# A change to a kernel

A Trainium2 kernel in raw Bass. Each change is traced through the code before it is run; then its result is given, and at the end why.

## The inputs

From the reference program:

~~~python
D_MODEL = 1024
BATCH = 1
SEQ = 512
DEPTH = 2
DEC_BATCH = 8
DEC_SEQ = 16
PAST_LEN = 128
CHUNK = 64
N_A = DEPTH // 2
N_B = DEPTH - N_A
GLA_HEADS = 4
GLA_DK = D_MODEL // 2 // GLA_HEADS
GLA_DV = D_MODEL // GLA_HEADS
GLA_RANK = 16
GLA_TAU = 16.0
GLA_BLOCK = 16
QK_W = GLA_HEADS * GLA_DK
V_W = GLA_HEADS * GLA_DV
GLA_IN = 2 * QK_W + 2 * V_W + GLA_RANK
ATT_HEADS = 16
ATT_KV_HEADS = 2
ATT_GROUP = ATT_HEADS // ATT_KV_HEADS
HEAD_DIM = D_MODEL // ATT_HEADS
KV_W = ATT_KV_HEADS * HEAD_DIM
WINDOW = 128
D_FF = 2816
CONV_W = 3
EPS = 1e-6
kernel_name = 'yoco_gla_swa_sink_convffn_stream_step'
_drawn_inputs = setup_inputs
def setup_inputs(seed: int = 0) -> dict:
    key = jax.random.key(seed)
    ks = jax.random.split(key, 32)
    f32 = jnp.float32
    def nrm(k, shape, scale=1.0):
        return jax.random.normal(k, shape, f32) * scale
    win_rows = min(WINDOW, PAST_LEN)
    return {
        'x_prompt': nrm(ks[0], (BATCH, SEQ, D_MODEL)),
        'x_sample': nrm(ks[1], (DEC_BATCH, DEC_SEQ, D_MODEL)),
        'state_gla': nrm(ks[2], (N_A, DEC_BATCH, GLA_HEADS, GLA_DK, GLA_DV)),
        'cache_k': nrm(ks[3], (DEC_BATCH, win_rows, ATT_KV_HEADS, HEAD_DIM)),
        'cache_v': nrm(ks[4], (DEC_BATCH, win_rows, ATT_KV_HEADS, HEAD_DIM)),
        'state_ffn_conv': nrm(ks[5], (DEPTH, DEC_BATCH, CONV_W - 1, 2 * D_FF)),
        'norm_mix': 1.0 + nrm(ks[6], (DEPTH, D_MODEL), 0.05),
        'norm_ffn': 1.0 + nrm(ks[7], (DEPTH, D_MODEL), 0.05),
        'norm_kv': 1.0 + nrm(ks[8], (D_MODEL,), 0.05),
        'norm_final': 1.0 + nrm(ks[9], (D_MODEL,), 0.05),
        'gla_w_in': nrm(ks[10], (N_A, D_MODEL, GLA_IN), D_MODEL ** -0.5),
        'gla_w_g2': nrm(ks[11], (N_A, GLA_RANK, QK_W), GLA_RANK ** -0.5),
        'gla_b_g2': nrm(ks[12], (N_A, QK_W), 0.1),
        'gla_g_onorm': 1.0 + nrm(ks[13], (N_A, GLA_DV), 0.05),
        'gla_w_out': nrm(ks[14], (N_A, V_W, D_MODEL), V_W ** -0.5),
        'w_kv': nrm(ks[15], (D_MODEL, 2 * KV_W), D_MODEL ** -0.5),
        'att_w_q': nrm(ks[16], (N_B, D_MODEL, ATT_HEADS * HEAD_DIM), D_MODEL ** -0.5),
        'att_sinks': nrm(ks[17], (N_B, ATT_HEADS), 1.0),
        'att_w_o': nrm(ks[18], (N_B, ATT_HEADS * HEAD_DIM, D_MODEL), (ATT_HEADS * HEAD_DIM) ** -0.5),
        'ffn_w_up': nrm(ks[19], (DEPTH, D_MODEL, 2 * D_FF), D_MODEL ** -0.5),
        'ffn_conv_w': nrm(ks[20], (DEPTH, CONV_W, 2 * D_FF), CONV_W ** -0.5),
        'ffn_conv_b': nrm(ks[21], (DEPTH, 2 * D_FF), 0.02),
        'ffn_w_down': nrm(ks[22], (DEPTH, D_FF, D_MODEL), D_FF ** -0.5),
    }
def setup_inputs(seed=0):
    import zlib
    import numpy as np
    out = dict(_drawn_inputs(seed))
    spreads = {}
    factors = {'att_sinks': 8.0, 'ffn_conv_b': 2.986}
    for name, (base, spread) in spreads.items():
        noise = np.random.default_rng([zlib.crc32(name.encode()), seed]).standard_normal(out[name].shape)
        drawn = base * np.exp(spread * noise) if base else spread * noise
        out[name] = __import__('jax').numpy.asarray(drawn.astype(out[name].dtype))
    for name, factor in factors.items():
        out[name] = (out[name] * factor).astype(out[name].dtype)
    return out
~~~

## The kernel

This version passes the check below. Parts that the changes do not touch are left out, as marked.

~~~python
from contextlib import ExitStack
import concourse.bass as bass
from concourse import mybir
ALU = mybir.AluOpType
ACT = mybir.ActivationFunctionType
AX = mybir.AxisListType
F32 = mybir.dt.float32
F32R = mybir.dt.float32r
BF16 = mybir.dt.bfloat16
D = 1024
SEQ = 512
NS, SL = 8, 16
T = SEQ + NS * SL
KT = D // 128
TT = T // 128
HALF = T // 2
H, DK, DV, RANK = 4, 128, 256, 16
# ... lines 18 to 24 left out
NH, HD, KVH, WIN, CH = 16, 64, 2, 128, 64
EPS = 1e-6
def build(nc, A, O):
    ctx = ExitStack()
    with ctx:
# ... lines 30 to 37 left out
        def sb(name, shape, dt=F32):
# ... lines 39 to 45 left out
        def sem(name):
            return ctx.enter_context(nc.semaphore(name))
        x_area, xs_area = area(4 * KT * T), area(8 * KT * T)
        X = at("x_res", [128, KT, T], F32, x_area)
        XH = at("x_hi", [128, KT, T], F32R, xs_area)
        XL = at("x_lo", [128, KT, T], F32R, xs_area + 4 * KT * T)
        WRAW = sb("w_raw", [128, 2, KT, 256])
        DRAW_AREA = top[0]
        DRAW = sb("d_raw", [128, 2, D])
        WH = sb("w_hi", [128, 4, KT, 128], F32R)
        WL = sb("w_lo", [128, 4, KT, 128], F32R)
# ... lines 57 to 60 left out
        ident = sb("ident", [128, 128])
        ones = sb("ones", [128, 128])
        RB = sb("rstd_cols", [128, T])
        RT = sb("rstd_rows", [128, TT])
        ss_area = area(4 * T)
        SS = at("sum_sq", [128, T], F32, ss_area)
        NVEC = 54
        NW = sb("vectors", [128, NVEC])
        CWT = sb("conv_taps", [128, 4, 2 * FT])
# ... lines 70 to 77 left out
        SSH = sb("head_sq", [128, 20])
        RH = sb("head_rstd", [128, 20])
        EO = sb("even_odd", [128, 2])
        HB = sb("head_bands", [128, NH])
        SKB = sb("sinks_by_head", [128, NH])
# ... lines 83 to 92 left out
        XIN = at("x_in", [128, TT, D], F32, e_area + 4 * KT * T)
        AB = at("gate_tail", [128, H, T], F32, e_area + 6 * KT * T)
        NRAW = at("vectors_raw", [NVEC, 128], F32, e_area)
        SQ = at("squares", [128, 2, T], F32, e_area + 12 * KT * T - 8 * T)
        GLS = at("gate_low", [128, T], F32, d_area)
        G2 = at("gate_up", [128, H * DK], F32, d_area + 4 * T)
# ... lines 99 to 122 left out
        def fb(name, shape, dt=F32):
# ... lines 124 to 142 left out
        QZ = at("q_0_q", [128, NS, KVH, 2, 4, SL], F32, e_area + 18432)
        KCT = at("seq_keys_cols", [128, KVH, NS, WIN + SL], F32, e_area + 26624)
# ... lines 145 to 147 left out
        VN = at("v_new", [SL, NS, KVH, 2, HD], F32, d_area + 6144)
        VCD = at("cache_v", [128, NS, KVH, 2, HD], F32, DRAW_AREA)
        VS = at("v_0_v_shifted", [128, TT - 1, KVH, 3 * HD], F32, k_area)
        NFB = at("norm_final_rows", [128, D], F32, xs_area + 4 * KT * T)
        FSQ = at("final_squares", [128, D], F32, e_area + 12 * KT * T - 8 * T)
        YO = at("y_rows", [128, TT, D], F32, xs_area)
# ... lines 154 to 160 stand in the diff
        full = sem("full")
        free = sem("free")
        hi_done = sem("hi_done")
        lo_done = sem("lo_done")
        dhi = sem("dhi")
        dlo = sem("dlo")
        xh_done = sem("xh_done")
        xl_done = sem("xl_done")
        sq_done = sem("sq_done")
        ss_done = sem("ss_done")
        rt_sq = sem("rt_sq")
        rstd = sem("rstd")
        s_spill = sem("s_spill")
        s_g2 = sem("s_g2")
# ... lines 175 to 225 left out
        s_out = sem("s_out")
        s_sink = sem("s_sink")
# ... lines 228 to 244 left out
        a_oh = sem("a_oh")
        a_ol = sem("a_ol")
        T_GL, T_KQ, T_VR, T_WO = 0, 2, 10, 26
# ... lines 248 to 261 stand in the diff
        U_Q, U_KT, U_KC = U_KV + 4, U_KV + 8, U_KV + 10
        U_AO = U_KC + 6
        U_F = [U_WO + KT, U_AO + KT]
        U_Y = U_F[1] + FFN_UNITS
        XF = [KT, 4 * KT]
# ... lines 267 to 273 stand in the diff
        SC_B, TR_B, O_B, ST_B, VR_B = 2, 3, 5, (4, 6, 7), (0, 1)
        def group_end(n):
            if n < 0:
# ... lines 277 to 280 left out
        V_MIX, V_FFN, V_KV, V_FIN, V_ON, V_BG = 0, 16, 32, 40, 48, 50
        def unit(u, n=HALF):
            return PS[:, 2 * (u % 4):2 * (u % 4) + 2, 0:n]
        def halves(ap):
            return ap.rearrange("p (a b) -> p a b", a=2)
        def f32(ap):
            return ap.bitcast(F32)
        def round_tile(act, n0, i=0, inc=1):
            p0 = n0 // 2
            act.wait_ge(s_raw[p0 % 2], 16 * (p0 // 2 + 1) + 16 * i)
            half = (n0 % 2) * 128
            act.activation(WH[:, n0 % 4, :, :], WRAW[:, p0 % 2, :, half:half + 128],
                           ACT.Copy).then_inc(hi_done, inc)
        def rest_tile(v, n0, i=0, inc=1):
            p0 = n0 // 2
            half = (n0 % 2) * 128
            v.wait_ge(hi_done, n0 + 1 + 4 * i)
            v.tensor_tensor(WL[:, n0 % 4, :, :], WRAW[:, p0 % 2, :, half:half + 128],
                            f32(WH[:, n0 % 4, :, :]), ALU.subtract).then_inc(lo_done, inc)
        def fm_tile(pe, n0, u0, i=0, wstep=4, ustep=4, fresh=None, beside=None):
            pe.wait_ge(lo_done, n0 + 1 + wstep * i)
            if u0 >= 4:
                pe.wait_ge(free, u0 - 3 + ustep * i)
            for k in range(KT):
                if fresh is not None:
                    pe.wait_ge(xl_done, fresh + k + 1)
                for a, (w, x) in enumerate(((WH, XH), (WH, XL), (WL, XH))):
                    for f in range(2):
                        mm = pe.matmul(PS[:, 2 * (u0 % 4) + f, 0:HALF], w[:, n0 % 4, k, :],
                                       x[:, k, f * HALF:(f + 1) * HALF],
                                       start=(k == 0 and a == 0), stop=(k == KT - 1 and a == 2))
            if beside is not None:
                mm = beside()
            mm.then_inc(full, 1)
        def fm_half(pe, n0, u0, f):
            for k in range(KT):
                for a, (w, x) in enumerate(((WH, XH), (WH, XL), (WL, XH))):
                    mm = pe.matmul(PS[:, 2 * (u0 % 4) + f, 0:HALF], w[:, n0 % 4, k, :],
                                   x[:, k, f * HALF:(f + 1) * HALF],
                                   start=(k == 0 and a == 0), stop=(k == KT - 1 and a == 2))
            return mm
        def tm_unit(pe, n0, u0, groups, i=0, fresh=None):
            pe.wait_ge(lo_done, n0 + 2 + 4 * i)
            pe.wait_ge(free, u0 - 3 + 8 * i)
            for f, t in enumerate(groups):
                for k in range(KT):
                    if fresh is not None:
                        pe.wait_ge(xl_done, fresh + k + 1)
                    for a, (x, w) in enumerate(((XH, WH), (XH, WL), (XL, WH))):
                        mm = pe.matmul(PS[:, 2 * (u0 % 4) + f, 0:256], x[:, k, 128 * t:128 * t + 128],
                                       w[:, n0 % 4:n0 % 4 + 2, k, :],
# ... lines 332 to 347 stand in the diff
        def load_table(act, f):
            if tables[0]:
                act.wait_ge(s_table, tables[0])
            act.activation(TBL[:, :], eps[:, 0:1], f).then_inc(s_table, 1)
            tables[0] += 1
# ... lines 353 to 378 stand in the diff
            v.wait_ge(xh_done, base + k + 1)
# ... lines 380 to 388 stand in the diff
            for j in range(KT):
                add_x(v, j, u0 + j)
                if j < KT - 1:
                    rest_tile(v, n0 + 4 + j)
            for k in range(KT):
                if k == 2:
                    rest_tile(v, n0 + 4 + KT - 1)
                rest_x(v, k, vec, base)
        def square_and_resplit(act, n0, u0, norm, vec):
            for j in range(KT - 1):
                act.wait_ge(full, u0 + j + 1)
                round_tile(act, n0 + 4 + j)
                act.wait_ge(free, u0 + j + 1)
                square_x(act, j, norm)
            act.wait_ge(full, u0 + KT)
            for k in range(KT):
                if k == 2:
                    round_tile(act, n0 + 4 + KT - 1)
                if k == 4:
                    act.wait_ge(free, u0 + KT)
                    square_x(act, KT - 1, norm)
                if k == KT - 1:
# ... lines 411 to 422 stand in the diff
            v.wait_ge(full, u0 + 1 + ustep * i)
            v.tensor_tensor(halves(X[:, m, :]), halves(X[:, m, :]), unit(u0), ALU.add).then_inc(free, inc)
# ... lines 425 to 431 left out
        def ffn_pe(pe, L):
            t0, u0 = T_F[L], U_F[L]
# ... lines 434 to 495 left out
            for q, ns in enumerate(TAILS):
                u = u0 + FFN_UNITS - 2 + q
                pe.wait_ge(free, u - 3)
                for j, n in enumerate(ns):
                    mm = pe.transpose(PS[0:72, 2 * (u % 4) + j // 4, 128 * (j % 4):128 * (j % 4) + 128],
                                      TLC[:, n, :, :].rearrange("p a b -> p (a b)"), ident[:, :])
                mm.then_inc(full, 1)
        def ffn_dve(v, L, last, nextvec, nextx):
            t0, u0 = T_F[L], U_F[L]
# ... lines 505 to 511 stand in the diff
                    inc = 1
                v.wait_ge(full, w + 1 + 12 * i)
# ... lines 514 to 519 left out
                nb = SEQ - HALF
                v.tensor_tensor(UB[:, j, 2:2 + HALF], PS[:, b, 0:HALF], RB[:, 0:HALF], ALU.mult)
                v.tensor_tensor(UB[:, j, 2 + HALF:2 + SEQ], PS[:, b + 1, 0:nb], RB[:, HALF:SEQ], ALU.mult)
                v.tensor_tensor(UB[:, j, SEQ + 2:CW].rearrange("p (s c) -> p s c", s=NS)[:, :, 2:2 + SL],
                                PS[:, b + 1, nb:HALF].rearrange("p (s c) -> p s c", s=NS),
                                RB[:, SEQ:T].rearrange("p (s c) -> p s c", s=NS), ALU.mult).then_inc(free, inc)
            def tile_col(j, i0, i):
                return (FT if j >= 2 else 0) + j % 2 + 2 * i0 + 2 * i
            def conv_taps(j, i0, i):
# ... lines 529 to 531 left out
                v.scalar_tensor_tensor(out=CB[:, j, :], in0=UB[:, j, 1:1 + CC], scalar=CWT[:, 1, bass.ds(c, 1)],
                                       in1=CB[:, j, :], op0=ALU.mult, op1=ALU.add).then_inc(conv, 1)
                v.wait_ge(conv, 2 * n + 1 + 8 * i)
                v.scalar_tensor_tensor(out=CB[:, j, :], in0=UB[:, j, 2:2 + CC], scalar=CWT[:, 2, bass.ds(c, 1)],
                                       in1=CB[:, j, :], op0=ALU.mult, op1=ALU.add).then_inc(conv, 1)
            def gate(j, i0, i):
# ... lines 538 to 543 left out
                v.tensor_tensor(Y[:, j, SEQ:T].rearrange("p (s c) -> p s c", s=NS), a, b, ALU.mult).then_inc(y_done, 1)
            def rest_y(j, i0, i):
                n = 2 * (NIT * L + i0) + j
                v.wait_ge(yh, n + 1 + 2 * i)
                v.tensor_tensor(YL[:, j, :], Y[:, j, :], f32(YH[:, j, :]), ALU.subtract).then_inc(yl, 1)
            def rest_down(c, i0, i):
                v.wait_ge(dhi, 4 * (NIT * L + i0) + c + 1 + 4 * i)
                v.tensor_tensor(DL[:, :, 256 * c:256 * c + 256], DRAW[:, :, 256 * c:256 * c + 256],
                                f32(DH[:, :, 256 * c:256 * c + 256]), ALU.subtract).then_inc(dlo, 1)
# ... lines 553 to 621 left out
        def ffn_act(act, L, last, nextvec, nextnorm):
            t0, u0 = T_F[L], U_F[L]
            def tap0(j, i0, i, w):
                c = (FT if j >= 2 else 0) + j % 2 + 2 * i0 + 2 * i
                act.wait_ge(free, w + 1 + 12 * i)
                act.activation(CB[:, j, :], UB[:, j, 0:CC], ACT.Identity, scale=CWT[:, 0, bass.ds(c, 1)],
                               bias=CWT[:, 3, bass.ds(c, 1)]).then_inc(t0_done, 1)
# ... lines 629 to 631 left out
            def round_y(j, i0, i):
                act.wait_ge(y_done, 2 * (NIT * L + i0) + j + 1 + 2 * i)
                act.activation(YH[:, j, :], Y[:, j, :], ACT.Copy).then_inc(yh, 1)
            def round_down(c, i0, i):
                act.activation(DH[:, :, 256 * c:256 * c + 256], DRAW[:, :, 256 * c:256 * c + 256],
                               ACT.Copy).then_inc(dhi, 1)
            def step(i0, i, first=False, ahead=True):
# ... lines 639 to 642 left out
                def tile_ahead(j, w):
                    if ahead:
                        act.wait_ge(full, w + 1 + 12 * i)
                        round_tile(act, t0 + 4 * i0 + j + 4, i)
# ... lines 647 to 649 left out
                            round_y(0, i0, i)
                        tile_ahead(j, u0 + b + u)
                        tap0(j, i0, i, u0 + b + u)
# ... lines 653 to 659 stand in the diff
                    tap0(j, i0, i, w)
                do_silu(1, i0, i)
                if final:
# ... lines 663 to 704 left out
        def conv_loads(sp, L):
# ... lines 706 to 708 left out
            sp.dma_start(CRAW[:, 0:3, :], A["ffn_conv_w"][L].rearrange("c (t p) -> t c p", p=128)).then_inc(s_str, 16)
            sp.dma_start(CRAW[:, 3, :], A["ffn_conv_b"][L].rearrange("(t p) -> t p", p=128)).then_inc(s_str, 16)
        def tail_stores(sp, L):
            sp.wait_ge(free, U_F[L] + FFN_UNITS)
# ... lines 713 to 719 left out
        def ffn_sp(sp, L):
            t0 = T_F[L]
            def step(i0, i):
                for q in range(2):
                    p0 = t0 // 2 + 2 * i0 + q
                    sp.wait_ge(lo_done, 2 * p0 - 2 + 4 * i)
                    src = A["ffn_w_up"][L].rearrange("(k p) n -> p k n", p=128)
                    sp.dma_start(WRAW[:, p0 % 2, :, :], src[:, :, bass.ds(q * DFF + 256 * i0 + 256 * i, 256)])\
                        .then_inc(s_raw[p0 % 2], 16)
# ... lines 729 to 736 left out
        def later_piece(sp, p):
            w, c = later[p]
            sp.wait_ge(lo_done, 2 * p - 2)
            sp.dma_start(WRAW[:, p % 2, :, :], w.rearrange("(k p) n -> p k n", p=128)[:, :, c:c + 256])\
                .then_inc(s_raw[p % 2], 16)
        def att_sp(sp):
# ... lines 743 to 748 left out
            for dup in range(2):
                for g in range(KVH):
                    sp.dma_start(KCR[:, :, g, dup, :], A["cache_k"][:, :, g, :].rearrange("s k d -> k s d")).then_inc(s_cache, 16)
            later_piece(sp, T_AQ // 2 + 2)
            sp.wait_ge(free, U_Q)
            sp.dma_start(VS[0:CH, :], VZ[CH:128, :]).then_inc(s_vs, 16)
            sp.dma_start(VS[CH:128, 0:TT - 2], VZ[0:CH, 1:TT - 1]).then_inc(s_vs, 16)
            for dup in range(2):
                for g in range(KVH):
                    sp.dma_start(VCD[:, :, g, dup, :], A["cache_v"][:, :, g, :].rearrange("s k d -> k s d")).then_inc(s_vn, 16)
            for p in range(T_AQ // 2 + 3, T_AO // 2 + 1):
                later_piece(sp, p)
            for s in range(NS):
                sp.dma_start(VN[:, s], V4[SL * s:SL * s + SL]).then_inc(s_vn, 16)
            for p in range(T_AO // 2 + 1, T_AO // 2 + 2):
                later_piece(sp, p)
            for s in range(NS):
                r = slice(SL * s, SL * s + SL)
                sp.dma_start(O["k_s"][s, WIN - SL:WIN], KD[r, TT - 1, :, 0, :]).then_inc(s_out, 16)
                sp.dma_start(O["v_s"][s, WIN - SL:WIN], V4[r, :, 0, :]).then_inc(s_out, 16)
            sp.dma_start(O["k_p"][0], KD[:, TT - 2, :, 0, :]).then_inc(s_out, 16)
            sp.dma_start(O["v_p"][0], VZ[:, TT - 2, :, 0:HD]).then_inc(s_out, 16)
# ... lines 771 to 773 left out
            sp.wait_ge(s_out, 16 * N_OUT)
# ... lines 775 to 780 left out
        N_OUT = 2 + 2 * NS + 2
        def stat_bank(j):
            return 2 * ((U_KV + j) % 4) + 1
# ... lines 784 to 790 stand in the diff
            mm.then_inc(s_stat, 1)
            pe.wait_ge(free, U_KV)
            for f in range(2):
                mm = pe.matmul(PS[:, stat_bank(1 + 2 * f), 0:HALF], ones[:, :], SS[:, f * HALF:(f + 1) * HALF],
# ... lines 795 to 798 left out
            fm_tile(pe, T_AQ, U_Q, fresh=3 * KT)
            for j in range(1, 4):
                fm_tile(pe, T_AQ + j, u_q(j))
# ... lines 802 to 878 left out
            for n in range(NATT + 3):
                if n < NATT:
                    scores(n)
                if n == NATT + 1:
                    pe.wait_ge(lo_done, T_AO + 1)
                    pe.wait_ge(a_ex, NATT - 1)
                    pe.wait_ge(a_ol, 4 * HALF // CH)
# ... lines 886 to 925 left out
        def att_dve(v):
            v.wait_ge(rt_sq, RC[2] + 1)
            v.reciprocal(RT[:, :], RT[:, :]).then_inc(rstd, 1)
            v.wait_ge(rstd, RC[2] + 1)
            v.wait_ge(azero, 5)
            for j, groups in enumerate(TMU):
# ... lines 932 to 936 left out
                if j == 1:
                    v.wait_ge(rt_sq, RC[2] + 2)
# ... lines 939 to 949 left out
            for half in range(2):
                rows = slice(CH * half, CH * half + CH)
# ... lines 952 to 979 left out
            def maxima(n):
# ... lines 981 to 984 left out
                v.tensor_reduce(NM[:, b, :], sc, AX.X, ALU.max).then_inc(a_chain, 1)
# ... lines 986 to 989 left out
                v.tensor_scalar(NM[:, b, :], NM[:, b, :], -1.0, None, ALU.mult).then_inc(a_nm, 1)
            def normalise(n):
                b = n % 2
                v.wait_ge(a_ex, n + 1)
                v.tensor_tensor(ES[:, b, :], ES[:, b, :], SE[:, b, :], ALU.add).then_inc(a_sum, 1)
                v.wait_ge(a_sum, 2 * n + 1)
                v.reciprocal(ES[:, b, :], ES[:, b, :]).then_inc(a_sum, 1)
# ... lines 997 to 1027 left out
        def att_act(act):
            load_table(act, ACT.Sqrt)
            act.wait_ge(s_stat, 1)
            act.activation(RT[:, :], PS[:, stat_bank(0), 0:TT], ACT.Sqrt, bias=eps[:, 0:1], scale=1.0 / D).then_inc(rt_sq, 1)
            act.wait_ge(s_stat, 2)
            for f in range(2):
                mm = act.activation(RB[:, f * HALF:(f + 1) * HALF], PS[:, stat_bank(1 + 2 * f), 0:HALF], ACT.Sqrt,
                                    bias=eps[:, 0:1], scale=1.0 / D)
            mm.then_inc(rt_sq, 1)
# ... lines 1037 to 1054 left out
            def to_sbuf(n):
# ... lines 1056 to 1061 left out
                if parts[-1] == CH:
                    w = 128 * len(parts)
                    k = 128 if len(parts) == 2 else CH
                    act.activation(o[0:k, :, 0:w], i_[0:k, :, 0:w], ACT.Copy).then_inc(a_pt, 1)
# ... lines 1066 to 1097 left out
        def final_act(act):
            load_table(act, ACT.Sqrt)
            for t in range(TT):
# ... lines 1101 to 1104 left out
                act.activation(FSQ[:, :], rows_unit(u), ACT.Square, accum_out=SSF[:, t:t + 1]).then_inc(ysq, 1)
                act.wait_ge(ysq, t + 1)
                act.activation(RT[:, t:t + 1], SSF[:, t:t + 1], ACT.Sqrt, bias=eps[:, 0:1], scale=1.0 / D).then_inc(rt_sq, 1)
        def rows_unit(u):
            return PS[:, 2 * (u % 4):2 * (u % 4) + 2, :].rearrange("p b c -> p (b c)")
        def final_dve(v):
            v.wait_ge(s_nfb, 16)
            for t in range(TT):
                u = U_Y + t
                v.wait_ge(rt_sq, RC[4] + t + 1)
                v.reciprocal(RT[:, t:t + 1], RT[:, t:t + 1]).then_inc(rstd, 1)
                v.wait_ge(rstd, RC[4] + t + 1)
                v.scalar_tensor_tensor(out=YO[:, t, :], in0=rows_unit(u), scalar=RT[:, t:t + 1], in1=NFB[:, :],
                                       op0=ALU.mult, op1=ALU.mult).then_inc(free, 1)
        def final_sp(sp):
            yp = O["y_p"][0].rearrange("(t p) d -> p t d", p=128)
            ys = O["y_s"].rearrange("s l d -> (s l) d")
            sp.wait_ge(full, U_F[1] + fu(NIT - 1) + 12)
            sp.dma_start(NFB[:, :], A["norm_final"].rearrange("(o n) -> o n", o=1).to_broadcast([128, D])).then_inc(s_nfb, 16)
            for t in range(TT):
                sp.wait_ge(free, U_Y + t + 1)
                sp.dma_start(yp[:, t, :] if t < TT - 1 else ys, YO[:, t, :]).then_inc(s_y, 16)
                if t < 4:
                    tail_store(sp, 1, t)
# ... lines 1129 to 1156 stand in the diff
                w, c = pieces[p]
                sp.wait_ge(lo_done, 2 * p - 2)
                sp.dma_start(WRAW[:, p % 2, :, :], w.rearrange("(k p) n -> p k n", p=128)[:, :, c:c + 256])\
                    .then_inc(s_raw[p % 2], 16)
            def state_in(h):
                if h:
                    sp.wait_ge(s_sout, 16 * h)
                sp.dma_start(S0[:, :, :], A["state_gla"][0, :, h].rearrange("s p d -> p s d")).then_inc(s_s0, 16)
            def state_out(h):
                sp.wait_ge(st_done, 8 * h + 4)
                sp.dma_start(O["gla_s"][0, :, h].rearrange("s p d -> p s d"), S0[:, :, :]).then_inc(s_sout, 16)
            def last_state_out(h):
                sp.wait_ge(st_done, 8 * h + 8)
                sp.dma_start(O["gla_p"][0, 0, h], ST[:, :]).then_inc(s_pout, 16)
# ... lines 1171 to 1176 stand in the diff
            piece(p_vr + 5)
            for h in range(H):
                state_out(h)
# ... lines 1180 to 1187 left out
            sp.dma_start(X[:, :, :], XSP).then_inc(s_xback, 16)
            piece(T_WO // 2 + 3)
            sp.wait_ge(full, U_WO)
            conv_loads(sp, 0)
# ... lines 1192 to 1214 stand in the diff
            pool.affine_select(out=HB[:, :], in_=HB[:, :], compare_op=ALU.is_ge, fill=0.0, base=0,
                               pattern=bands, channel_multiplier=1).then_inc(azero, 1)
            pool.wait_ge(azero, 2)
# ... lines 1218 to 1224 stand in the diff
            m0 = MASK[:, 0, :].rearrange("p (b r) -> p b r", r=BLK)
            views = [(m0, 128 // BLK, BLK)]
            for l in range(1, 4):
# ... lines 1228 to 1233 left out
            for l, (v, ns, w) in enumerate(views):
# ... lines 1235 to 1244 left out
            pool.wait_ge(full, U_Z + 4)
# ... lines 1246 to 1256 left out
            clear_sums(pool, 1)
            for k in range(KT):
                add_squares(pool, k, 1)
        NMASK = 1 + 4 + 4 + 4
# ... lines 1261 to 1281 stand in the diff
            pe.wait_ge(s_g2, 16)
            for h in range(H):
# ... lines 1284 to 1291 stand in the diff
                vr_group(pe, m)
            gla_pe(pe)
            pe.wait_ge(att, STEPS)
# ... lines 1295 to 1297 left out
            for n, (g, p) in enumerate(OT_PARTS):
# ... lines 1299 to 1305 left out
                for kt in range(4 * p, 4 * p + 4):
                    mm = pe.transpose(PS[:, 2 * ((U_OT + g) % 4) + p, 128 * (kt % 4):128 * (kt % 4) + 128],
                                      RS[:, g, 128 * kt:128 * kt + 128], ident[:, :])
                mm.then_inc(full if p else ot_part, 1)
            pe.wait_ge(lo_done, T_WO + 1)
# ... lines 1311 to 1313 left out
            fm_half(pe, T_WO, U_WO, 1).then_inc(full, 1)
            for j in range(1, 4):
                fm_tile(pe, T_WO + j, U_WO + j)
# ... lines 1317 to 1344 stand in the diff
                for j in range(4):
                    v.wait_ge(full, U_KQ + j + 1 + 4 * i)
                    v.tensor_tensor(halves(kq_view(i, j)), unit(U_KQ + j), halves(RB[:, :]), ALU.mult)\
# ... lines 1348 to 1355 stand in the diff
            v.memset(M16[:, 0:T:BLK], 0.0).then_inc(dve, 1)
            v.memset(M128[:, 0:SEQ:128], 0.0).then_inc(dve, 1)
            v.memset(M128[:, SEQ:T:SL], 0.0).then_inc(dve, 1)
            for h in range(H):
                v.wait_ge(full, U_Z + h + 1)
                v.wait_ge(s_mn, h + 1)
                v.tensor_scalar(halves(LA[:, h, :]), unit(U_Z + h), NW[:, V_BG + h:V_BG + h + 1], 0.0,
                                ALU.add, ALU.min).then_inc(free, 1)
# ... lines 1364 to 1367 left out
            v.tensor_tensor(LA[:, :, :], LA[:, :, :], AB[:, :, :], ALU.subtract).then_inc(s_la, 1)
# ... lines 1369 to 1402 left out
        def head_root(act, h):
            c = slice(TT * h, TT * h + TT)
            act.wait_ge(osq, TT * (h + 1))
            act.activation(RH[:, c], SSH[:, c], ACT.Sqrt, scale=1.0 / DV, bias=eps[:, 1:2]).then_inc(rt_h, 1)
        def head_inverse(v, h):
            c = slice(TT * h, TT * h + TT)
            v.wait_ge(rt_h, 2 * h + 1)
            v.reciprocal(RH[:, c], RH[:, c]).then_inc(rt_h, 1)
        def scale_head(e, h, g):
            r_, n = RS[:, g, DV * h:DV * h + DV], RH[:, TT * h + g:TT * h + g + 1]
            if h == H - 1:
                return e.tensor_scalar(r_, r_, n, None, ALU.mult)
            return e.activation(r_, r_, ACT.Copy, scale=n)
        OT_PARTS = [(g, p) for p in range(2) for g in range(4)] + [(TT - 1, 0), (TT - 1, 1)]
        def ot_views(g, p, e):
            i_ = PS[:, 2 * ((U_OT + g) % 4) + p, :].rearrange("p (c e q) -> p c e q", c=2, e=2)[:, :, e, :]
# ... lines 1419 to 1435 stand in the diff
                for j in range(4):
                    act.wait_ge(full, U_KQ + j + 1 + 4 * i)
                    round_tile(act, T_KQ + 4 + j, i)
            for h in range(H):
                act.wait_ge(full, U_Z + h + 1)
                act.activation(halves(AB[:, h, :]), unit(U_Z + h), ACT.Abs, bias=NW[:, V_BG + h:V_BG + h + 1])\
                    .then_inc(s_mn, 1)
            act.wait_ge(s_mn, H)
            act.activation(AB[:, :, :], AB[:, :, :], ACT.Exp, scale=-1.0).then_inc(s_mn, 1)
            act.wait_ge(s_mn, H + 1)
            act.activation(AB[:, :, :], AB[:, :, :], ACT.Ln, bias=1.0).then_inc(s_mn, 1)
# ... lines 1447 to 1473 left out
        def vr_group(pe, m):
            n0 = T_VR + 2 * (m // TT)
            t = GO[m % TT]
            pe.wait_ge(lo_done, n0 + 2)
# ... lines 1478 to 1486 left out
        def vr_evict(e, m):
# ... lines 1488 to 1490 left out
            if is_v:
                e.tensor_scalar(V[:, t, DV * (h % 2):DV * (h % 2) + DV], i_, r, None, ALU.mult).then_inc(v_free, 1)
            elif h == 0:
                e.tensor_scalar(RS[:, t, 0:DV], i_, r, None, ALU.mult).then_inc(r_free, 1)
            else:
                e.activation(RS[:, t, DV * h:DV * h + DV], i_, ACT.Copy, scale=r).then_inc(r_free, 1)
# ... lines 1497 to 1501 left out
        def gla_pe(pe):
            pe.wait_ge(s_mask, NMASK)
            def scores(n):
# ... lines 1505 to 1514 left out
                pe.transpose(PS[:, TR_B, 0:128], kr(s)[:, 128 * g:128 * g + 128], ident[:, :]).then_inc(tr_full, 1)
# ... lines 1516 to 1570 left out
        def gla_sums(v, h):
# ... lines 1572 to 1575 left out
            v.tensor_tensor_scan(B16[:, :], M16[:, :], LA[:, h, :], 0.0, ALU.mult, ALU.add).then_inc(cum, 1)
            v.tensor_tensor_scan(B128[:, :], M128[:, :], LA[:, h, :], 0.0, ALU.mult, ALU.add).then_inc(cum, 1)
# ... lines 1578 to 1736 left out
        def gla_act(act):
            def keys(n):
# ... lines 1739 to 1741 left out
                if GO[n % TT] == TT - 1:
                    act.activation(KTK[:, 2 * (n % 2), :], PS[:, TR_B, 0:128], ACT.Copy, scale=EO[:, 0:1])
                    act.activation(KTK[:, 2 * (n % 2) + 1, :], PS[:, TR_B, 0:128], ACT.Copy,
                                   scale=EO[:, 1:2]).then_inc(kt_done, 1)
# ... lines 1746 to 1831 left out
def kernel(**inputs):
# ... lines 1833 to 1836 left out
    arrays, A, O = {}, {}, {}
    for name in INPUTS:
        a = np.ascontiguousarray(inputs[name])
        arrays[f"in_{name}_dram"] = a
        A[name] = nc.dram_tensor(f"in_{name}_dram", a.shape, mybir.dt.from_np(a.dtype), kind="ExternalInput").ap()
    for i, (name, shape) in enumerate(OUTPUTS):
        O[name] = nc.dram_tensor(f"out_{i}_dram", shape, F32, kind="ExternalOutput").ap()
# ... lines 1844 to 1846 left out
~~~

## The check

Each version is built for the chip and then run in the instruction-level simulator with its race detector on. The run must end, and the outputs must be finite and agree with the reference within bounds. A version can fail by a data race, a semaphore race, a deadlock, NaN or inf, wrong values, a read of memory that it has not written, or a refusal by the build. The simulator fills memory that was never written with NaN and refuses most reads of bytes that still belong to an earlier tile.

## Change 1, to the kernel above

~~~diff
--- before.py
+++ after.py
@@ -154,7 +154,8 @@
         PS = ctx.enter_context(nc.psum_tensor("ps", [128, 8, 512], F32))
         XSP = nc.dram_tensor("x_spill", [128, KT, T], F32, kind="Internal").ap()
         s_const = sem("s_const")
-        s_xin = sem("s_xin")
+        s_xin = [[sem(f"s_xin{t}_half{f}") for t in range(TT)] for f in range(2)]
+        xsq_done = sem("xsq_done")
         s_raw = [sem("s_raw0"), sem("s_raw1")]
         s_draw = sem("s_draw")
         s_setup = sem("s_setup")
@@ -248,14 +249,15 @@
         T_F = [34, 96]
         T_KV, T_AQ, T_AO = 78, 80, 88
         w_in = A["gla_w_in"][0]
-        pieces = [(w_in, 2 * H * DK + 2 * H * DV + RANK - 128)]
+        pieces = [(w_in, 2 * H * DK + 2 * H * DV)]
         pieces += [(w_in, H * DK + 256 * n) for n in range(2)] + [(w_in, 256 * n) for n in range(2)]
         pieces += [(w_in, 2 * H * DK + H * DV * (1 - n % 2) + DV * (n // 2)) for n in range(2 * H)]
         pieces += [(A["gla_w_out"][0], 256 * n) for n in range(4)]
         later = {T_KV // 2: (A["w_kv"], 0)}
         later.update({T_AQ // 2 + n: (A["att_w_q"][0], 256 * n) for n in range(4)})
         later.update({T_AO // 2 + n: (A["att_w_o"][0], 256 * n) for n in range(4)})
-        U_C, U_X, U_GL, U_KQ, U_Z = 0, 1, 9, 12, 20
+        U_C, U_X, U_RS, U_GL, U_KQ, U_Z = 0, 1, 9, 10, 12, 20
+        X_SLOTS, RS_SLOT, GL_SLOT = (2, 3, 0), 2, 1
         U_OT, U_WO = 24, 29
         FFN_UNITS = 6 + 12 * (NIT - 1) + 2 + KT
         U_KV = U_WO + KT + FFN_UNITS
@@ -267,7 +269,7 @@
         XLF = [KT, 4 * KT]
         NORM_F = [1, 3]
         RC = [0, 2, 3, 5, 6]
-        STATS_READ = [0, U_GL + 3, U_F[0] + 3, U_Q + 1]
+        STATS_READ = [0, U_GL + 2, U_F[0] + 3, U_Q + 1]
         GO = [TT - 1] + list(range(TT - 1))
         STEPS = H * TT
         GROUPS = 2 * STEPS
@@ -332,16 +334,10 @@
                                        start=(k == 0 and a == 0), stop=(k == KT - 1 and a == 2))
             mm.then_inc(full, 1)
         def stat_cols(pe, u, norm):
-            pe.wait_ge(ss_done, (KT + 1) * (norm + 1))
+            pe.wait_ge(ss_done, (KT + 1) * norm)
             pe.wait_ge(free, u - 3)
             for f in range(2):
                 mm = pe.matmul(PS[:, 2 * (u % 4) + f, 0:HALF], ones[:, :], SS[:, f * HALF:(f + 1) * HALF],
-                               start=True, stop=True)
-            mm.then_inc(full, 1)
-        def stat_rows(pe, u):
-            pe.wait_ge(free, u - 3)
-            for t in range(TT):
-                mm = pe.matmul(PS[:, 2 * (u % 4), t:t + 1], SS[:, 128 * t:128 * t + 128], ones[:, 0:1],
                                start=True, stop=True)
             mm.then_inc(full, 1)
         tables = [0]
@@ -353,26 +349,17 @@
         def root_cols(act, u):
             act.wait_ge(full, u + 1)
             act.activation(halves(RB[:, :]), unit(u), ACT.Sqrt, bias=eps[:, 0:1], scale=1.0 / D).then_inc(rt_sq, 1)
-        def root_rows(act, u):
-            act.wait_ge(full, u + 1)
-            act.activation(RT[:, :], PS[:, 2 * (u % 4), 0:TT], ACT.Sqrt, bias=eps[:, 0:1],
-                           scale=1.0 / D).then_inc(rt_sq, 1)
-        def roots(act, u, rows):
+        def roots(act, u):
             load_table(act, ACT.Sqrt)
             root_cols(act, u)
-            if rows:
-                root_rows(act, u + 1)
         SSF = sb("final_sums", [128, TT])
         TBL = sb("table_out", [128, 1])
         eps = EPSC = sb("eps", [128, 2])
         EV = sb("bands", [128, 4])
         assert top[0] <= 229344, top[0]
-        def invert(v, count, rows):
+        def invert(v, count):
             v.wait_ge(rt_sq, count + 1)
             v.reciprocal(RB[:, :], RB[:, :]).then_inc(rstd, 1)
-            if rows:
-                v.wait_ge(rt_sq, count + 2)
-                v.reciprocal(RT[:, :], RT[:, :]).then_inc(rstd, 1)
         def round_x(act, k, vec):
             act.activation(XH[:, k, :], X[:, k, :], ACT.Copy, scale=NW[:, vec + k:vec + k + 1]).then_inc(xh_done, 1)
         def rest_x(v, k, vec, base):
@@ -380,9 +367,9 @@
             v.scalar_tensor_tensor(out=XL[:, k, :], in0=X[:, k, :], scalar=NW[:, vec + k:vec + k + 1],
                                    in1=f32(XH[:, k, :]), op0=ALU.mult, op1=ALU.subtract).then_inc(xl_done, 1)
         def square_x(act, k, norm, k2=None, i=0):
-            n = KT * norm + k
-            if n >= 2:
-                act.wait_ge(ss_done, (KT + 1) * norm + k + 4 * i)
+            n = (KT + 1) * (norm - 1) + k
+            if n:
+                act.wait_ge(ss_done, n + 4 * i)
             x = X[:, k, :] if k2 is None else X[:, bass.ds(k2, 1), :].rearrange("p a t -> p (a t)")
             act.activation(SQ[:, k % 2, :], x, ACT.Square).then_inc(sq_done, 1)
         def add_and_resplit(v, n0, u0, vec, base):
@@ -411,12 +398,11 @@
                     act.wait_ge(free, u0 + KT)
                 round_x(act, k, vec)
         def clear_sums(pool, norm):
-            if norm:
-                pool.wait_ge(full, STATS_READ[norm])
+            pool.wait_ge(full, STATS_READ[norm])
             pool.memset(SS[:, :], 0.0).then_inc(ss_done, 1)
         def add_squares(pool, k, norm, i=0):
-            n = (KT + 1) * norm + k
-            pool.wait_ge(sq_done, KT * norm + k + 1 + 4 * i)
+            n = (KT + 1) * (norm - 1) + k
+            pool.wait_ge(sq_done, KT * (norm - 1) + k + 1 + 4 * i)
             pool.wait_ge(ss_done, n + 1 + 4 * i)
             pool.tensor_tensor(SS[:, :], SS[:, :], SQ[:, k % 2, :], ALU.add).then_inc(ss_done, 1)
         def add_x(v, m, u0, i=0, ustep=12, inc=1):
@@ -505,7 +491,7 @@
             def evac(j, u, i, i0, first):
                 w = u0 + u
                 if first and j == 0:
-                    invert(v, RC[NORM_F[L]], False)
+                    invert(v, RC[NORM_F[L]])
                     v.wait_ge(rstd, RC[NORM_F[L]] + 1)
                     inc = 2
                 else:
@@ -653,7 +639,7 @@
                 for j, u in zip((0, 1), gu):
                     w = u0 + b + u
                     if first and j == 0:
-                        roots(act, u0 + 2, False)
+                        roots(act, u0 + 2)
                     tile_ahead(j, w)
                     if j == 1:
                         do_silu(0, i0, i)
@@ -784,7 +770,7 @@
         def att_pe(pe):
             for j in range(2):
                 tm_unit(pe, T_KV, U_KV + j, TMU[j], fresh=2 * KT if j == 0 else None)
-            pe.wait_ge(ss_done, (KT + 1) * 3)
+            pe.wait_ge(ss_done, (KT + 1) * 2)
             for t in range(TT):
                 mm = pe.matmul(PS[:, stat_bank(0), t:t + 1], SS[:, 128 * t:128 * t + 128], ones[:, 0:1],
                                start=True, stop=True)
@@ -1129,28 +1115,29 @@
             sp.wait_ge(s_y, 16 * TT)
             sp.wait_ge(s_tout, 2 * 128)
             sp.wait_ge(s_out, 16 * N_OUT)
-        def front_sp(sp):
-            xp = A["x_prompt"][0].rearrange("(t p) d -> p t d", p=128)
-            xs = A["x_sample"].rearrange("s l d -> (s l) d")
+        def vector_loads(act):
             vecs = ((0, A["norm_mix"].rearrange("l (k p) -> (l k) p", p=128)),
                     (16, A["norm_ffn"].rearrange("l (k p) -> (l k) p", p=128)),
                     (32, A["norm_kv"].rearrange("(k p) -> k p", p=128)),
                     (40, A["norm_final"].rearrange("(k p) -> k p", p=128)),
                     (48, A["gla_g_onorm"][0].rearrange("(k p) -> k p", p=128)),
                     (50, A["gla_b_g2"][0].rearrange("(k p) -> k p", p=128)))
-            for t, (r, v) in enumerate(vecs):
-                if t < TT:
-                    sp.dma_start(XIN[:, t, :], xp[:, t, :] if t < TT - 1 else xs).then_inc(s_xin, 16)
-                sp.dma_start(NRAW[r:r + v.shape[0], :], v).then_inc(s_const, 16)
-            for p, (w, c) in enumerate(pieces[:2]):
-                n = 256 if p else 128
-                sp.dma_start(WRAW[:, p, :, 0:n], w.rearrange("(k p) n -> p k n", p=128)[:, :, c:c + n])\
-                    .then_inc(s_raw[p], 16)
-            sp.dma_start(SKB[:, :], A["att_sinks"].to_broadcast([128, NH])).then_inc(s_sink, 16)
-            for o, c in (("k_s", "cache_k"), ("v_s", "cache_v")):
-                sp.dma_start(O[o][:, 0:WIN - SL], A[c][:, SL:WIN]).then_inc(s_out, 16)
-            sp.wait_ge(s_setup, 1)
-            sp.dma_start(G2[128 - RANK:128, :], A["gla_w_g2"][0]).then_inc(s_g2, 16)
+            for r, v in vecs:
+                act.dma_start(NRAW[r:r + v.shape[0], :], v).then_inc(s_const, 16)
+        def front_sp(sp):
+            xp = A["x_prompt"][0].rearrange("(t p) d -> p t d", p=128)
+            xs = A["x_sample"].rearrange("s l d -> (s l) d")
+            for f in range(2):
+                c = slice(D // 2 * f, D // 2 * f + D // 2)
+                for t in range(TT):
+                    sp.dma_start(XIN[:, t, c], xp[:, t, c] if t < TT - 1 else xs[:, c]).then_inc(s_xin[f][t], 16)
+                if f == 0:
+                    w, o = pieces[0]
+                    sp.dma_start(WRAW[:, 0, :, 0:RANK], w.rearrange("(k p) n -> p k n", p=128)[:, :, o:o + RANK])\
+                        .then_inc(s_raw[0], 16)
+            w, o = pieces[1]
+            sp.dma_start(WRAW[:, 1, :, :], w.rearrange("(k p) n -> p k n", p=128)[:, :, o:o + 256]).then_inc(s_raw[1], 16)
+            sp.dma_start(G2[0:RANK, :], A["gla_w_g2"][0]).then_inc(s_g2, 16)
             sp.wait_ge(free, U_X + KT)
             sp.dma_start(XSP, X[:, :, :]).then_inc(s_spill, 16)
             def piece(p):
@@ -1171,6 +1158,10 @@
             p_vr = T_VR // 2
             for p in range(2, p_vr + 4):
                 piece(p)
+                if p == 2:
+                    sp.dma_start(SKB[:, :], A["att_sinks"].to_broadcast([128, NH])).then_inc(s_sink, 16)
+                    for o, c in (("k_s", "cache_k"), ("v_s", "cache_v")):
+                        sp.dma_start(O[o][:, 0:WIN - SL], A[c][:, SL:WIN]).then_inc(s_out, 16)
             sp.wait_ge(full, U_Z + 4)
             state_in(0)
             piece(p_vr + 4)
@@ -1192,23 +1183,19 @@
             sp.wait_ge(s_sout, 16 * H)
             sp.wait_ge(s_pout, 16 * H)
         def front_pool(pool):
-            pool.memset(G2[:, :], 0.0).then_inc(s_setup, 1)
             pool.memset(ident[:, :], 0.0).then_inc(s_setup, 1)
             pool.memset(ones[:, :], 1.0).then_inc(s_setup, 1)
             pool.memset(EPSC[:, 0:1], EPS)
             pool.memset(EPSC[:, 1:2], DK * EPS).then_inc(s_setup, 1)
             pool.memset(EV[:, :], 1.0).then_inc(s_setup, 1)
-            pool.wait_ge(s_setup, 5)
+            pool.wait_ge(s_setup, 4)
             pool.affine_select(out=ident[:, :], in_=ident[:, :], compare_op=ALU.not_equal, fill=1.0, base=0,
                                pattern=[[-1, 128]], channel_multiplier=1).then_inc(s_setup, 1)
             pool.affine_select(out=EV[:, :], in_=EV[:, :], compare_op=ALU.is_ge, fill=0.0, base=0,
                                pattern=[[-2 * SL, 4]], channel_multiplier=1).then_inc(s_setup, 1)
-            pool.wait_ge(s_setup, 7)
+            pool.wait_ge(s_setup, 6)
             pool.affine_select(out=EV[:, :], in_=EV[:, :], compare_op=ALU.is_ge, fill=0.0, base=SL - 1,
                                pattern=[[2 * SL, 4]], channel_multiplier=-1).then_inc(s_setup, 1)
-            clear_sums(pool, 0)
-            for k in range(KT):
-                add_squares(pool, k, 0)
             pool.memset(HB[:, :], 1.0).then_inc(azero, 1)
             pool.wait_ge(azero, 1)
             bands = [[0, KVH], [-SL, 4], [-HD, 2]]
@@ -1218,7 +1205,6 @@
             pool.affine_select(out=HB[:, :], in_=HB[:, :], compare_op=ALU.is_ge, fill=0.0, base=SL - 1,
                                pattern=[[0, KVH], [SL, 4], [HD, 2]], channel_multiplier=-1).then_inc(azero, 1)
             pool.wait_ge(s_spill, 16)
-            pool.wait_ge(xl_done, KT)
             pool.memset(MASK[:, :, :], 0.0).then_inc(s_mask, 1)
             pool.wait_ge(s_mask, 1)
             n = 1
@@ -1261,21 +1247,41 @@
         def kq_view(i, j):
             return QK[:, bass.ds(4 * i + j, 1), :].rearrange("p a t -> p (a t)")
         def front_pe(pe):
-            pe.wait_ge(s_setup, 8)
+            pe.wait_ge(s_setup, 7)
             pe.wait_ge(s_const, 16 * 6)
             pe.transpose(PS[:, 0, 0:NVEC], NRAW[:, :], ident[0:NVEC, 0:NVEC]).then_inc(full, 1)
-            pe.wait_ge(s_xin, 16 * TT)
-            for k in range(KT):
-                u = U_X + k
-                if u >= 4:
-                    pe.wait_ge(free, u - 3)
+            def to_columns(k):
                 for t in range(TT):
-                    mm = pe.transpose(PS[:, 2 * (u % 4) + t // 4, 128 * (t % 4):128 * (t % 4) + 128],
+                    if k % 4 == 0:
+                        pe.wait_ge(s_xin[k // 4][t], 16)
+                    if t == 0 and k >= 2:
+                        pe.wait_ge(free, U_X + k - 2 if k >= 3 else U_C + 1)
+                    mm = pe.transpose(PS[:, 2 * X_SLOTS[k % 3] + t // 4, 128 * (t % 4):128 * (t % 4) + 128],
                                       XIN[:, t, 128 * k:128 * k + 128], ident[:, :])
                 mm.then_inc(full, 1)
-            fm_tile(pe, T_GL, U_GL, fresh=0)
-            stat_cols(pe, U_GL + 1, 0)
-            stat_rows(pe, U_GL + 2)
+            def low_rank(k):
+                pe.wait_ge(xl_done, k + 1)
+                for a, (w, x) in enumerate(((WH, XH), (WH, XL), (WL, XH))):
+                    for f in range(2):
+                        mm = pe.matmul(PS[0:RANK, 2 * GL_SLOT + f, 0:HALF], w[:, T_GL % 4, k, 0:RANK],
+                                       x[:, k, f * HALF:(f + 1) * HALF],
+                                       start=(k == 0 and a == 0), stop=(k == KT - 1 and a == 2))
+                return mm
+            for k in range(3):
+                to_columns(k)
+            pe.wait_ge(lo_done, T_GL + 2)
+            for k in range(KT):
+                if k + 3 < KT:
+                    to_columns(k + 3)
+                if k == KT - 1:
+                    pe.wait_ge(free, U_X + 7)
+                    pe.wait_ge(rstd, 2)
+                    for f in range(2):
+                        mm = pe.matmul(PS[:, 2 * RS_SLOT + f, 0:HALF], ones[:, :], SS[:, f * HALF:(f + 1) * HALF],
+                                       start=True, stop=True)
+                    mm.then_inc(full, 1)
+                mm = low_rank(k)
+            mm.then_inc(full, 2)
             with pe.Fori(0, 2) as i:
                 for j in range(4):
                     fm_tile(pe, T_KQ + j, U_KQ + j, i)
@@ -1284,8 +1290,8 @@
                 u = U_Z + h
                 pe.wait_ge(free, u - 3)
                 for f in range(2):
-                    mm = pe.matmul(PS[:, 2 * (u % 4) + f, 0:HALF], G2[:, DK * h:DK * h + DK],
-                                   GLS[:, f * HALF:(f + 1) * HALF], start=True, stop=True)
+                    mm = pe.matmul(PS[:, 2 * (u % 4) + f, 0:HALF], G2[0:RANK, DK * h:DK * h + DK],
+                                   GLS[0:RANK, f * HALF:(f + 1) * HALF], start=True, stop=True)
                 mm.then_inc(full, 1)
             pe.wait_ge(free, U_Z + 4)
             for m in range(2 * TT):
@@ -1317,28 +1323,40 @@
             for j in range(4, 8):
                 fm_tile(pe, T_WO + j, U_WO + j)
         def front_dve(v):
+            v.wait_ge(s_setup, 7)
             v.wait_ge(full, 1)
             v.tensor_copy(NW[:, :], PS[:, 0, 0:NVEC]).then_inc(free, 1)
             v.wait_ge(free, 1)
             for k in range(KT):
-                u = U_X + k
-                v.wait_ge(full, u + 1)
-                v.tensor_copy(X[:, k, 0:512], PS[:, 2 * (u % 4), :])
-                v.tensor_copy(X[:, k, 512:T], PS[:, 2 * (u % 4) + 1, 0:T - 512]).then_inc(free, 1)
-                if k:
-                    rest_x(v, k - 1, V_MIX, 0)
+                x = x_columns(k)
+                v.wait_ge(xh_done, k + 1)
+                v.scalar_tensor_tensor(out=XL[:, k, :], in0=x, scalar=NW[:, V_MIX + k:V_MIX + k + 1],
+                                       in1=f32(XH[:, k, :]), op0=ALU.mult, op1=ALU.subtract).then_inc(xl_done, 1)
+                v.tensor_copy(X[:, k, :], x).then_inc(free, 1)
+                if k == 0:
+                    v.wait_ge(hi_done, T_GL + 2)
+                    v.tensor_tensor(WL[:, T_GL % 4, :, 0:RANK], WRAW[:, 0, :, 0:RANK], f32(WH[:, T_GL % 4, :, 0:RANK]),
+                                    ALU.subtract).then_inc(lo_done, 2)
+                if k == 3:
+                    v.tensor_reduce(EO[:, 0:1], EV[:, :], AX.X, ALU.add).then_inc(dve, 1)
+                    v.wait_ge(dve, 1)
+                    v.tensor_scalar(EO[:, 1:2], EO[:, 0:1], -1.0, 1.0, ALU.mult, ALU.add).then_inc(dve, 1)
                 if k == 4:
-                    rest_tile(v, T_GL, inc=2)
-            rest_x(v, KT - 1, V_MIX, 0)
-            rest_tile(v, 2)
+                    v.wait_ge(xsq_done, 2 * TT)
+                    v.tensor_tensor(RT[:, :], SSH[:, 0:TT], SSH[:, TT:2 * TT], ALU.add).then_inc(xsq_done, 1)
+                    rest_tile(v, 2)
+                if k == 5:
+                    v.wait_ge(rt_sq, 1)
+                    v.reciprocal(RT[:, :], RT[:, :]).then_inc(rstd, 1)
+                    v.wait_ge(rstd, 1)
+                    for t in range(TT):
+                        mm = v.tensor_scalar(SS[:, 128 * t:128 * t + 128], ident[:, :], RT[:, t:t + 1], None, ALU.mult)
+                    mm.then_inc(rstd, 1)
             rest_tile(v, 3)
-            v.wait_ge(s_setup, 8)
-            v.tensor_reduce(EO[:, 0:1], EV[:, :], AX.X, ALU.add).then_inc(dve, 1)
-            v.wait_ge(dve, 1)
-            v.tensor_scalar(EO[:, 1:2], EO[:, 0:1], -1.0, 1.0, ALU.mult, ALU.add).then_inc(dve, 1)
-            invert(v, 0, True)
-            v.wait_ge(rstd, 2)
-            v.tensor_tensor(halves(GLS[:, :]), unit(U_GL), halves(RB[:, :]), ALU.mult).then_inc(free, 3)
+            v.wait_ge(full, U_GL + 2)
+            v.wait_ge(rt_sq, 2)
+            v.tensor_tensor(halves(GLS[0:RANK, :]), PS[0:RANK, 2 * GL_SLOT:2 * GL_SLOT + 2, 0:HALF],
+                            halves(RB[0:RANK, :]), ALU.mult).then_inc(free, 3)
             for n in (4, 5):
                 rest_tile(v, n)
             with v.Fori(0, 2) as i:
@@ -1348,8 +1366,6 @@
                         .then_inc(free, 1)
                     rest_tile(v, T_KQ + 4 + j, i)
             v.wait_ge(s_spill, 16)
-            v.wait_ge(xh_done, KT)
-            v.wait_ge(sq_done, KT)
             v.memset(M16[:, :], 1.0).then_inc(dve, 1)
             v.memset(M128[:, :], 1.0).then_inc(dve, 1)
             v.wait_ge(dve, 4)
@@ -1419,17 +1435,42 @@
             o_ = [x[:, 4 * p:4 * p + 4, 128 * g:128 * g + 128].rearrange("p (c e) q -> p c e q", e=2)[:, :, e, :]
                   for x in (XH, XL)]
             return i_, o_[0], o_[1]
+        def x_columns(k):
+            b = 2 * X_SLOTS[k % 3]
+            return PS[:, b:b + 2, :].rearrange("p b c -> p (b c)")[:, 0:T]
         def front_act(act):
+            def squares(n):
+                t, f = n % TT, n // TT
+                act.wait_ge(s_xin[f][t], 16)
+                if n >= 2:
+                    act.wait_ge(xsq_done, n - 1)
+                act.activation(SQ[:, n % 2, 0:D // 2], XIN[:, t, D // 2 * f:D // 2 * f + D // 2], ACT.Square,
+                               accum_out=SSH[:, n:n + 1]).then_inc(xsq_done, 1)
+            vector_loads(act)
+            act.wait_ge(s_setup, 3)
+            load_table(act, ACT.Sqrt)
+            for n in range(TT):
+                squares(n)
+            act.wait_ge(free, U_C + 1)
             for k in range(KT):
-                act.wait_ge(free, U_X + k + 1)
-                round_x(act, k, V_MIX)
-                square_x(act, k, 0)
-                if k == 2:
-                    round_tile(act, T_GL, inc=2)
-            round_tile(act, 2)
+                act.wait_ge(full, U_X + k + 1)
+                act.activation(XH[:, k, :], x_columns(k), ACT.Copy, scale=NW[:, V_MIX + k:V_MIX + k + 1])\
+                    .then_inc(xh_done, 1)
+                if k == 0:
+                    act.wait_ge(s_raw[0], 16)
+                    act.activation(WH[:, T_GL % 4, :, 0:RANK], WRAW[:, 0, :, 0:RANK], ACT.Copy).then_inc(hi_done, 2)
+                elif k <= 4:
+                    for n in {1: (0,), 2: (1,), 3: (2, 3), 4: (4,)}[k]:
+                        squares(TT + n)
+                if k == 4:
+                    round_tile(act, 2)
+                if k == 5:
+                    act.wait_ge(xsq_done, 2 * TT + 1)
+                    act.activation(RT[:, :], RT[:, :], ACT.Sqrt, bias=eps[:, 0:1], scale=1.0 / D).then_inc(rt_sq, 1)
             round_tile(act, 3)
-            roots(act, U_GL + 1, True)
-            act.wait_ge(full, U_GL + 1)
+            act.wait_ge(full, U_RS + 1)
+            act.activation(halves(RB[:, :]), PS[:, 2 * RS_SLOT:2 * RS_SLOT + 2, 0:HALF], ACT.Copy).then_inc(rt_sq, 1)
+            act.wait_ge(full, U_GL + 2)
             for n in (4, 5):
                 round_tile(act, n)
             with act.Fori(0, 2) as i:
~~~

### Trace

1. The hunks in order.
 - Semaphores: `s_xin` becomes ten, indexed `[f][t]`; `xsq_done` is new.
 - Constants: `pieces[0]` column; `U_RS, U_GL = 9, 10`; `X_SLOTS=(2,3,0)`, `RS_SLOT=2`, `GL_SLOT=1`; `STATS_READ[1]`.
 - Helpers: `stat_cols`, `square_x`, `add_squares`, `clear_sums` and the `att_pe` wait drop one norm; `stat_rows`, `root_rows` and the `rows` argument go.
 - SP/ACT loads: XIN by halves, 16 weight columns, G2 rows 0..15, vector loads on ACT, SKB and cache copies later.
 - Pool: no G2 memset, no norm-0 sums, `xl_done` wait gone.
 - PE, DVE, ACT: new front loops over banks 0..7, SSH, RT, SS, RB, SQ, XH, XL, X, WH, WL.

2. `full` totals. The vector transpose gives 1, eight `to_columns` reach 9, the SS product gives 10 = `U_RS + 1`, and `mm.then_inc(full, 2)` gives 12 = `U_KQ`. `to_columns(7)` is issued at loop k=4, before the SS product at k=7. `STATS_READ[1] = U_GL + 2 = 12` equals the old 9+3. `free`: NW 1, X copies 2..9, GLS +3 = 12, as before.

3. Can a column slot be overwritten early? Slots by k are 2,3,0,2,3,0,2,3, or banks 4-5, 6-7, 0-1. k=2 waits `free>=1`, so the NW read of bank 0 is over. k=3 waits `U_X+1 = 2`, X copy 0. k=5 waits 4, copy 2. k=7 waits 6, copy 4. Each is the previous user of its slot. ACT also reads the slot, but DVE waits `xh_done >= k+1` before its own read, so the copy's increment covers ACT. That wait also keeps ACT and DVE from reading one bank together, the collision that the Trainium skill's PSUM page warns of.

4. Banks of the other products. `low_rank` accumulates in banks 2-3, used by no column. Its start flag is set only at k=0, a=0 per bank, and transposes go to other banks, so no clear falls in the middle. The SS product goes to banks 4-5, last used by k=6; `wait_ge(free, U_X + 7)` is 8, copy 6. ACT copies RB from banks 4-5 after `full>=10`, while PE writes only 2-3 and, with U=12, 0-1.

5. What does the next user of these banks wait for? `fm_tile` for U=12 takes banks 0-1 with `free>=9`: copy 5 is covered. U=13 takes 2-3 with `free>=10`, which only the GLS increment to 12 meets. U=14 takes 4-5 with `free>=11`; GLS waited `rt_sq>=2`, which ACT gives when it has read those banks. U=15 takes 6-7; copy 7 is covered by 9. No collision.

6. Deadlock over the four engines. PE sends columns 0,1,2, then waits `lo_done>=2`: DVE at k=0 after `hi_done>=2`, ACT at k=0 after `s_raw[0]`. SP starts that load without any wait. PE k=0 waits copy 0 and `xl_done 1`; k=4 waits copy 4, which DVE does before its `xsq_done` wait. ACT k=4 needs `full>=6`, column 4, issued at PE k=1 after copy 1. ACT then does the last square (total 10) and `round_tile(2)`. DVE k=4 adds into RT (11) and runs `rest_tile(2)` on `hi_done 3`. ACT k=5 writes XH 5, then waits 11 and roots; DVE k=5 waits `rt_sq 1`. PE k=7 waits copy 6 and `rstd 2`, both reached without `low_rank(7)`. The last DVE trip needs column 7, already sent. The loop closes nowhere on itself.

7. Squares. `n=0..4` precede the columns; k=1..4 give (0),(1),(2,3),(4), ten in all. `n=2` waits 1 and `n=9` waits 8, so SQ[n-2] is finished. SSH columns 0..9 are all written, and RT reads 0:5 and 5:10. Each read of XIN waits its own `s_xin[f][t]>=16`, one DMA per semaphore; the skill's DMA page states that only the full 16 means landed. PE waits all five t at k=0 and k=4. `xsq_done` takes DVE's increment only after all ten of ACT's, so no earlier wait can be met by it.

8. Values. RT holds the token sums in [token, t] form; Sqrt then reciprocal. SS[:,128t:] = ident times RT column t, and `ones` times SS gives RB[p,n] = RT[n%128, n//128], the inverse root in every partition. RB therefore needs no reciprocal, and `halves(RB)` is used as before. The pointer scalar RT is read after `wait_ge(rstd, 1)`, which meets the Vector page's warning about stale statistics. RC[1]=2 agrees: `rt_sq` is 2; `rstd` is 2.

9. Low-rank change. 2*512+2*1024 = 3072 is the gate's first column, and 3072:3088 is loaded into WRAW[:,0,:,0:16]. WH and WL use only those 16, the output is partitions 0..15, GLS and G2 use rows 0..15, and the product contracts over those 16. Does dropping the G2 memset expose unwritten rows? Both operands are sliced `[0:RANK]`, and `s_g2>=16` is waited, so no. WRAW slot 0 is next loaded by piece 2 at `lo_done>=2`, after both readers. WH slot 0 is next written by `round_tile(4)` after `full>=12`.

10. Setup counts: four memsets reach 4, two selects 6, one more 7. ACT waits 3, reached by the second EPSC memset. Is the first EPSC memset done then? Each Q7 core works in its own order, and an instruction completes when all eight have, so yes. DVE waits 7 before ident and EV. NRAW's six pieces cover 16+16+8+8+2+4 = 54 rows, waited at 96.

11. Removed waits before MASK, M16 and M128, which are written once X is spilled. X's readers were XH, XL and squares; now XH and XL read PSUM and squares read XIN, so the spill is X's only reader here. `s_spill` follows `free>=9`: every X copy, column and XL write is over. DVE waited `xsq_done>=10` before that, so SQ and XIN are idle too, wherever the left-out areas place these masks. Later, AB overlaps the last half of XIN, but follows U_Z.

12. Later norms. For norm 1, clear gives `ss_done` 1 and the eight adds reach 9; `stat_cols` waits 9. `square_x` k=2 waits 2, the add that read SQ[0]. Norm 2 starts at 9 and `att_pe` waits 18 = 9*2. `sq_done` starts at `KT*(norm-1)`. `n==0` happens only for norm 1, k=0, where SQ has no unread data. SS is cleared after `full>=12`, past the SS product.

13. Operands. `x_columns` is 640 contiguous fp32 across two banks, the shape `rows_unit` also uses; XL has one PSUM input, as the PSUM page demands. The GLS multiply has PSUM and SBUF inputs, both from partition 0. Pool reads no PSUM. SKB and the cache copies move, but `s_out` still totals `N_OUT`. No SBUF tensor is added. The ten extra semaphores are small beside the 256 on the core, of which some are reserved, though the full list is left out.

14. Weighed: no count disagrees. The riskiest new access is the SS product into banks 4-5, whose reader ACT must finish before U=14; `v.wait_ge(rt_sq, 2)` ahead of the GLS increment closes it. The rest of the doubt lies in left-out lines that may use the renumbered counters directly. The forecast is a pass.

Verdict before the run: it passes the check (chance of passing: 85 in 100).

### Result

The version passed the check. It also gave the right result on a Trainium2 chip.

## Why change 1 passed

A near version failed with a data race:

~~~text
RaceCondition: Single-core race (core 0)
WRITE(w_hi_54) without proper synchronization with prior op READ(w_hi_54) which is PE instruction #89, but this WRITE is only synchronized with PE instructions through #85.
Prior Instruction I-4525 :  PE Matmult out=[dt.float32@ps_set+1536:[[4096, 16], [1, 320]]] in=[dt.float32r@x_lo_51_set+4800:[[5120, 128], [1, 320]], dt.float32r@w_hi_54_set+896:[[4096, 128], [1, 16]]] start_tensor_calc=False stop_tensor_calc=False tile_size=(128, 32) tile_position=(0, 0) 
[cut]
~~~

From that version to this one:

~~~diff
--- before.py
+++ after.py
@@ -157,5 +157,4 @@
         s_xin = [[sem(f"s_xin{t}_half{f}") for t in range(TT)] for f in range(2)]
         xsq_done = sem("xsq_done")
-        diag_done = sem("diag_done")
         s_raw = [sem("s_raw0"), sem("s_raw1")]
         s_draw = sem("s_draw")
@@ -1277,5 +1276,5 @@
                 if k == KT - 1:
                     pe.wait_ge(free, U_X + 7)
-                    pe.wait_ge(diag_done, 1)
+                    pe.wait_ge(rstd, 2)
                     for f in range(2):
                         mm = pe.matmul(PS[:, 2 * RS_SLOT + f, 0:HALF], ones[:, :], SS[:, f * HALF:(f + 1) * HALF],
@@ -1353,5 +1352,5 @@
                     for t in range(TT):
                         mm = v.tensor_scalar(SS[:, 128 * t:128 * t + 128], ident[:, :], RT[:, t:t + 1], None, ALU.mult)
-                    mm.then_inc(diag_done, 1)
+                    mm.then_inc(rstd, 1)
             rest_tile(v, 3)
             v.wait_ge(full, U_GL + 2)
@@ -1472,4 +1471,5 @@
             act.wait_ge(full, U_RS + 1)
             act.activation(halves(RB[:, :]), PS[:, 2 * RS_SLOT:2 * RS_SLOT + 2, 0:HALF], ACT.Copy).then_inc(rt_sq, 1)
+            act.wait_ge(full, U_GL + 2)
             for n in (4, 5):
                 round_tile(act, n)
~~~

The easiest place to break is weight slot 0. `low_rank` reads `w[:, T_GL % 4, k, 0:RANK]`, slot 0, up to k=7. ACT's `round_tile(act, n0)` for n=4 writes `WH[:, n0 % 4, :, :]`, slot 0 again. The SS product raises `full` to 10 before `low_rank(7)` is issued, so `act.wait_ge(full, U_RS + 1)` does not cover that read. The line that does is `act.wait_ge(full, U_GL + 2)`: 12 arrives only with `mm.then_inc(full, 2)` on the last low-rank matmul. The Trainium skill's TensorE page says matmuls complete in program order, so 12 covers the earlier ones.

The near version lacks that line. Its message fits: weight offset 896 is 7 × 128, so k=7; `x_lo` offset 4800 is 7 × 640 + 320, so the second half; PSUM offset 1536 is bank 3. That is the last read of WH. In issue order it is the fourth matmul after the SS pair, so #89 puts the pair's end at #85, exactly the point the write was ordered with. The message as printed does not name the writer, but in the near version's printed lines the one write of slot 0 that is ordered after the SS pair and after no later matmul is ACT's rounding of tile 4.

The deciding rule, that a write must be ordered after the last reader, comes from the message; the counts come from the code.

The trace in hindsight. The forecast was right. Step 9 decided it: "WH slot 0 is next written by `round_tile(4)` after `full>=12`" names the very pair that raced in the near version, and step 2 supplies the 12.



Step 14 ranked the SS product's banks as the riskiest access; that place is sound, but the near run points to the WH reuse instead.

Step 11 rested on left-out areas for the masks ("wherever the left-out areas place these masks"), and step 13 on the unseen semaphore list. The pass settles both doubts for the checker, and step 14's doubt about left-out lines using the renumbered counters. The right result on the chip shows only that the chip run succeeded.

To carry over. When a product is inserted before the last matmul of an accumulation and shares its counter, check that whoever overwrites the weights waits for the accumulation's own final count, not for the inserted product's.
